# A change to a kernel

A Trainium2 kernel in Tile. Each change is traced through the code before it is run; then its result is given, and at the end why.

## The inputs

From the reference program:

~~~python
D_MODEL = 1024
BATCH = 1
SEQ = 2048
DEPTH = 1
CHUNK = 64
D_MIX = D_MODEL
M_WIDTH = D_MIX // 2
M_HEADS = 4
M_HEAD_DIM = M_WIDTH // M_HEADS
M_CONV = 4
F_WIDTH = D_MIX // 4
F_HEADS = 4
F_HEAD_DIM = F_WIDTH // F_HEADS
Q_BLOCK = 128
C_WIDTH = D_MIX - M_WIDTH - F_WIDTH
C_GROUPS = 4
C_KERNEL = 31
RMS_EPS = 1e-6
LN_EPS = 1e-5
IN_WIDTHS = (M_WIDTH, M_WIDTH, M_WIDTH, M_WIDTH, M_WIDTH, M_HEADS, M_HEADS,
             F_WIDTH, F_WIDTH, F_WIDTH, F_WIDTH, F_HEADS,
             C_WIDTH, C_WIDTH, C_WIDTH)
D_IN = 5 * M_WIDTH + 2 * M_HEADS + 4 * F_WIDTH + F_HEADS + 3 * C_WIDTH
kernel_name = "hybrid_mlstm_fox_conformer_adaln"
_first_inputs = setup_inputs
_narrow_inputs = setup_inputs
~~~

The reference program's inputs, by name, type and shape:

~~~text
x: float32 [1, 2048, 1024]
c: float32 [1, 1024]
norm_g: float32 [1, 1024]
w_ada: float32 [1, 1024, 3072]
b_ada: float32 [1, 3072]
w_in: float32 [1, 1024, 4364]
b_in: float32 [1, 4364]
m_conv_w: float32 [1, 4, 1024]
m_conv_b: float32 [1, 1024]
m_hn_g: float32 [1, 512]
c_dw_w: float32 [1, 31, 256]
c_dw_b: float32 [1, 256]
c_ln_g: float32 [1, 256]
c_ln_b: float32 [1, 256]
w_out: float32 [1, 1024, 1024]
final_g: float32 [1024]
~~~

## The kernel

This version passes the check below. Parts that the changes do not touch are left out, as marked.

~~~python
from contextlib import ExitStack
import concourse.bass as bass
import concourse.tile as tile
from concourse import mybir
from concourse.masks import make_identity
from concourse._compat import with_exitstack
F32 = mybir.dt.float32
F32R = mybir.dt.float32r
AF = mybir.ActivationFunctionType
ALU = mybir.AluOpType
AX = mybir.AxisListType
PSUM = bass.MemoryType.PSUM
DRAM = bass.MemoryType.DRAM
P = 128
S = 2048
D = 1024
KT = D // P
DIN = 4364
TB = 512
NB = S // TB
NTT = TB // P
# ... lines 22 to 24 left out
NEG = -1e30
MQ, MK, MV, MO, MZ, MI = 0, 512, 1024, 1536, 2048, 2560
FQ, FK, FV, FZ, FF = 2568, 2824, 3080, 3336, 3592
CA, CG, CZ = 3596, 3852, 4108
# ... lines 29 to 31 left out
def tile_hybrid_trunk(
# ... lines 33 to 48 left out
    w_out: bass.AP,
    final_g: bass.AP,
    out: bass.AP,
):
    nc = tc.nc
    v, s, g, pe, dma = nc.vector, nc.scalar, nc.gpsimd, nc.tensor, nc.sync
    def dram(ap, offset, pattern):
        return bass.AP(tensor=ap.tensor, offset=offset, ap=pattern)
    def rows(ap, offset, n):
        return dram(ap, offset, [[P, n], [1, P]])
    def bcast(ap, offset, n):
# ... lines 60 to 67 stand in the diff
    v_d = scratch.tile([S // P, P, H * P], F32, name="v_d")
    nb_d = scratch.tile([H, S], F32, name="nb_d")
    rr_d = scratch.tile([NB, H, TB], F32, name="rr_d")
    ir_d = scratch.tile([NB, H, TB], F32, name="ir_d")
    ident = const.tile([P, P], F32, name="ident")
    make_identity(nc, ident)
    one = const.tile([P, 1], F32, name="one")
    g.memset(one, 1.0)
# ... lines 76 to 81 left out
    gs = const.tile([P, KT], F32, name="gs")
    shift = const.tile([P, KT], F32, name="shift")
    csil = const.tile([P, KT], F32, name="csil")
    halo_m = const.tile([P, 8, 3], F32, name="halo_m")
    halo_c = const.tile([P, 2, 30], F32, name="halo_c")
    mcar = const.tile([H, 1], F32, name="mcar")
    ncar = const.tile([H, 1], F32, name="ncar")
    for t in (halo_m, halo_c, mcar, ncar):
        g.memset(t, 0.0)
    cpool = ctx.enter_context(tc.tile_pool(name="cpool", bufs=10))
    hhpool = ctx.enter_context(tc.tile_pool(name="hhpool", bufs=HHB))
    spool = ctx.enter_context(tc.tile_pool(name="spool", bufs=4))
    left1 = ExitStack()
# ... lines 95 to 101 stand in the diff
    psm = ps1.enter_context(tc.tile_pool(name="psm", bufs=3, space=PSUM))
    btok = xpool.tile([P, 268 + 1024], F32, name="btok", tag="btok", bufs=1)
    def hprep(b, pre=None):
        xts = []
        for tt in range(NTT):
            xt = xpool.tile([P, D], F32, name=f"x{b}_{tt}", tag="x", bufs=4)
            dma.dma_start(xt, x[0, b * TB + tt * P : b * TB + (tt + 1) * P, :])
            s2 = xpool.tile([P, 2], F32, name=f"s2{b}_{tt}", tag="s2", bufs=4)
            for n in range(2):
                sq = xpool.tile([P, TB], F32, name=f"sq{b}_{tt}{n}", tag="hf", bufs=2)
                s.activation(sq, xt[:, n * TB : (n + 1) * TB], AF.Square, accum_out=s2[:, n : n + 1])
            ss = xpool.tile([P, 1], F32, name=f"ss{b}_{tt}", tag="ss", bufs=4)
            v.tensor_tensor(ss, s2[:, 0:1], s2[:, 1:2], op=ALU.add)
            v.tensor_scalar(ss, ss, 1.0 / D, RMS_EPS, op0=ALU.mult, op1=ALU.add)
            g.tensor_tensor(ss, ss, nhalf[:, 0:1], op=ALU.pow)
            v.tensor_scalar(xt, xt, ss, None, op0=ALU.mult)
            xts.append(xt)
        hi, lo = [], []
        for k in range(KT):
            if pre is not None:
                pre(k)
            pt = psx.tile([P, 512], F32, name=f"xT{b}_{k}", tag="x")
            for tt in range(NTT):
                pe.transpose(pt[:, tt * P : (tt + 1) * P], xts[tt][:, k * P : (k + 1) * P], ident)
            hf = xpool.tile([P, TB], F32, name=f"hf{b}_{k}", tag="hf", bufs=2)
            s.activation(hf, pt, AF.Identity, bias=shift[:, k : k + 1], scale=gs[:, k : k + 1])
            hh = hhpool.tile([P, TB], F32R, name=f"hh{b}_{k}", tag="hh")
            hl = hpool.tile([P, TB], F32R, name=f"hl{b}_{k}", tag="hl", bufs=HLB)
            s.copy(hh, hf)
            (g if b == 0 else v).tensor_tensor(hl, hf, hh.bitcast(F32), op=ALU.subtract)
            hi.append(hh)
            lo.append(hl)
        return hi, lo
    def split_unit(name, pieces):
        width = sum(n for _, n in pieces)
        whs, wls = [], []
        for hf in range(2):
            wr = wraw.tile([P, 4, 268], F32, name=f"wr_{name}_{hf}", tag="wr")
            o = 0
            for col, n in pieces:
                dma.dma_start(
                    wr[:, :, o : o + n],
                    dram(w_in, hf * 4 * P * DIN + col, [[DIN, P], [P * DIN, 4], [1, n]]),
                )
                o += n
            wh = wsp.tile([P, 4, 268], F32R, name=f"wh_{name}_{hf}", tag="wh")
            wl = wsp.tile([P, 4, 268], F32R, name=f"wl_{name}_{hf}", tag="wl")
            s.copy(wh[:, :, 0:width], wr[:, :, 0:width])
            g.tensor_tensor(
                wl[:, :, 0:width], wr[:, :, 0:width], wh.bitcast(F32)[:, :, 0:width], op=ALU.subtract
            )
            whs.append(wh)
            wls.append(wl)
# ... lines 155 to 173 stand in the diff
    stages = []
    def prefetch():
        if upos[0] < len(useq):
            uready.append((useq[upos[0]][0], split_unit(*useq[upos[0]])))
            upos[0] += 1
    def run_stage():
        if stages:
            stages.pop(0)()
    def load_unit(name):
        if len(uready) < 2:
            prefetch()
        for _ in range(min(6, len(backlog))):
            backlog.pop(0)()
        run_stage()
        nm, w = uready.pop(0)
# ... lines 189 to 194 stand in the diff
                return psm.tile([P, 512], F32, name=name, tag="m")
        return psp.tile([P, 512], F32, name=name, tag="p")
    def mm_cm(name, w, h, m):
        ps = proj_psum(f"pc_{name}")
        cs = slice(m * P, (m + 1) * P)
        n = 0
        for k in range(KT):
            wh, wl = w[0][k // 4][:, k % 4, cs], w[1][k // 4][:, k % 4, cs]
# ... lines 203 to 208 stand in the diff
        cs = slice(tt * P, (tt + 1) * P)
        n = 0
        for k in range(KT):
            wh, wl = w[0][k // 4][:, k % 4, 0:width], w[1][k // 4][:, k % 4, 0:width]
            for a, r in ((h[0][k], wh), (h[0][k], wl), (h[1][k], wh)):
                pe.matmul(ps[:, 0:width], a[:, cs], r, start=(n == 0), stop=(n == 3 * KT - 1))
                n += 1
        return ps
    def unit_v(b, h):
        w = load_unit(f"v{b}")
        G = G2[b % 2]
        for tt in range(NTT):
            vs = spool.tile([P, H * P], F32R, name=f"vs{b}{tt}", tag="sph")
            ps = mm_tm(f"v{b}_{tt}", w, h, tt, 268)
            vf = cpool.tile([P, 542], F32, name=f"vf{b}_{tt}", tag="c")[:, 0:256]
            v.tensor_tensor(vf, ps[:, 0:256], btok[:, 0:256], op=ALU.add)
            v.tensor_tensor(
                G[:, tt, :].rearrange("p (a e) -> p a e", e=32)[:, :, 0:4],
                ps[:, 256:268].rearrange("p (a e) -> p a e", e=4),
                btok[:, 256:268].rearrange("p (a e) -> p a e", e=4),
                op=ALU.add,
            )
            vv = vf.rearrange("p (a b e) -> p a b e", b=2, e=64)
            vo = vs.rearrange("p (a b e) -> p a b e", b=2, e=128)
            hi = [vo[:, :, 0, 0:64], vo[:, :, 1, 64:128]]
            lo = [vo[:, :, 0, 64:128], vo[:, :, 1, 0:64]]
            for i in range(2):
                s.copy(hi[i], vv[:, :, i, :])
                v.tensor_tensor(lo[i], vv[:, :, i, :], hi[i].bitcast(F32), op=ALU.subtract)
            dma.dma_start(v_d[b * NTT + tt], vs.bitcast(F32))
        return G
    def gates(b, G):
# ... lines 241 to 249 left out
        for tt in range(NTT):
# ... lines 251 to 268 left out
        for cc in range(NTT):
            sl = slice(cc * P, (cc + 1) * P)
            last = cc * P + P - 1
# ... lines 272 to 284 left out
        for tt in range(NTT):
            pe.transpose(pg2[:, tt * 96 : (tt + 1) * 96], T2[:, tt * P : (tt + 1) * P], ident[0:96, 0:96])
        gc = mpool.tile([P, NTT, 96], F32, name=f"gc{b}", tag="gc", bufs=2)
        v.tensor_copy(gc, pg2[:, 0 : NTT * 96].rearrange("p (t e) -> p t e", e=96))
        return gc
    def unit_fqk(b, h, which):
        w = load_unit(f"f{which}{b}")
        dst = (q_d, k_d)[which]
        for m in range(2):
            ps = mm_cm(f"f{which}{b}_{m}", w, h, m)
            qf = cpool.tile([P, 542], F32, name=f"qf{which}{b}{m}", tag="c")[:, 0:TB]
            if which == 0:
                s.activation(qf, ps, AF.Identity, bias=colse[:, m : m + 1], scale=0.125)
            else:
                s.activation(qf, ps, AF.Identity, bias=cols[:, R_BFQ + 2 + m : R_BFQ + 3 + m])
            hi = spool.tile([P, TB], F32R, name=f"qh{which}{b}{m}", tag="sph")
            lo = spool.tile([P, TB], F32R, name=f"ql{which}{b}{m}", tag="spl")
            s.copy(hi, qf)
            v.tensor_tensor(lo, qf, hi.bitcast(F32), op=ALU.subtract)
            dma.dma_start(dst[m, 0, :, b * TB : (b + 1) * TB], hi.bitcast(F32))
            dma.dma_start(dst[m, 1, :, b * TB : (b + 1) * TB], lo.bitcast(F32))
    def silu2(name, ps, bcol, pool, tag, bufs):
        f = cpool.tile([P, 542], F32, name=f"f_{name}", tag="c")[:, 0:TB]
        s.activation(f, ps, AF.Identity, bias=cols[:, bcol : bcol + 1])
        t = cpool.tile([P, 542], F32, name=f"t_{name}", tag="c")[:, 0:TB]
        s.activation(t, ps, AF.Tanh, bias=colsh[:, bcol : bcol + 1], scale=0.5)
        o = pool.tile([P, 542], F32, name=f"o_{name}", tag=tag, bufs=bufs)[:, 0:TB]
        v.scalar_tensor_tensor(o, t, 1.0, f, op0=ALU.add, op1=ALU.mult)
        return o
    def unit_fz(b, h):
        w = load_unit(f"fz{b}")
        for m in range(2):
            if m == 1:
                run_stage()
            ps = mm_cm(f"fz{b}_{m}", w, h, m)
            o = silu2(f"fz{b}_{m}", ps, R_BFZ + m, cpool, "c", 10)
            dma.dma_start(sfz_d[m * P : (m + 1) * P, b * TB : (b + 1) * TB], o)
    def store_y(name, yv, row, b):
        hi = spool.tile([P, TB], F32R, name=f"yh_{name}", tag="sph")
        lo = spool.tile([P, TB], F32R, name=f"yl_{name}", tag="spl")
        s.copy(hi, yv)
        v.tensor_tensor(lo, yv, hi.bitcast(F32), op=ALU.subtract)
        dma.dma_start(yt_hi[row : row + P, b * TB : (b + 1) * TB], hi.bitcast(F32))
        dma.dma_start(yt_lo[row : row + P, b * TB : (b + 1) * TB], lo.bitcast(F32))
    def units_conv(b, h):
# ... lines 330 to 335 stand in the diff
            av.append(f)
# ... lines 337 to 342 stand in the diff
            u = cpool.tile([P, 542], F32, name=f"uc{b}_{m}", tag="c")
            g.tensor_copy(u[:, 0:30], halo_c[:, m, :])
            v.scalar_tensor_tensor(u[:, 30:542], t, 1.0, av[m][:, 0:TB], op0=ALU.add, op1=ALU.mult)
            g.tensor_copy(halo_c[:, m, :], u[:, TB : TB + 30])
            acc = cpool.tile([P, 542], F32, name=f"ac{b}_{m}", tag="c")[:, 0:TB]
            s.activation(acc, u[:, 0:TB], AF.Identity, bias=cols[:, R_DWB + m : R_DWB + m + 1],
                         scale=dww[:, m : m + 1])
            for j in range(1, 31):
                backlog.append(lambda acc=acc, u=u, i=2 * j + m, j=j: v.scalar_tensor_tensor(
                    acc, u[:, j : j + TB], dww[:, i : i + 1], acc, op0=ALU.mult, op1=ALU.add))
            accs.append(acc)
        return accs
# ... lines 355 to 367 stand in the diff
            for i in range(8):
                v.bn_stats(bs[:, i, 0:6], pd[:, i * 64 : (i + 1) * 64])
                v.bn_aggr(bs[:, i, 6:8], bs[:, i, 0:6])
            v.tensor_scalar(bs[:, :, 7], bs[:, :, 7], LN_EPS, None, op0=ALU.add)
            g.tensor_tensor(bs[:, :, 7], bs[:, :, 7], nhalf, op=ALU.pow)
            xt = cpool.tile([P, 542], F32, name=f"xtc{b}_{m}", tag="c")[:, 0:TB]
            xt3 = xt.rearrange("p (a e) -> p a e", e=64)
# ... lines 375 to 381 stand in the diff
            t = cpool.tile([P, 542], F32, name=f"tcv{b}_{m}", tag="c")[:, 0:TB]
            s.activation(t, px, AF.Tanh, bias=colsh[:, R_LNB + m : R_LNB + m + 1],
                         scale=colsh[:, R_LNG + m : R_LNG + m + 1])
            s.activation(xn, px, AF.Identity, bias=cols[:, R_LNB + m : R_LNB + m + 1],
# ... lines 386 to 392 stand in the diff
        g.memset(v1[:, :, :, 128:129], 1.0)
        for tt in range(NTT):
            ps = mm_tm(f"mv{b}{pr}{tt}", w, h, tt, 256)
            o = 268 + 256 * pr
            v.tensor_tensor(
                v1[:, tt, :, 0:128],
                ps[:, 0:256].rearrange("p (a e) -> p a e", e=P),
                btok[:, o : o + 256].rearrange("p (a e) -> p a e", e=P),
                op=ALU.add,
            )
        w = load_unit(f"mo{b}_{pr}")
        so = mpool.tile([P, NTT, 256], F32, name=f"so{b}{pr}", tag="so", bufs=2)
        for tt in range(NTT):
            ps = mm_tm(f"mo{b}{pr}{tt}", w, h, tt, 256)
            o = 268 + 512 + 256 * pr
            v.tensor_tensor(so[:, tt, :], ps[:, 0:256], btok[:, o : o + 256], op=ALU.add)
            s.activation(so[:, tt, :], so[:, tt, :], AF.Tanh, scale=0.5)
        g.tensor_scalar(so, so, 1.0, 0.5, op0=ALU.add, op1=ALU.mult)
        return v1, so
    def units_qk(b, h, hd):
        w = load_unit(f"qk{b}_{hd}")
        res = []
        for m in range(2):
            i = m * 4 + hd
            ps = mm_cm(f"qk{b}_{hd}_{m}", w, h, m)
            u = cpool.tile([P, 542], F32, name=f"um{b}_{hd}_{m}", tag="c")
            g.tensor_copy(u[:, 0:3], halo_m[:, i, :])
            s.activation(u[:, 3 : 3 + TB], ps, AF.Identity, bias=cols[:, R_BQK + i : R_BQK + i + 1])
            g.tensor_copy(halo_m[:, i, :], u[:, TB : TB + 3])
            acc = mpool.tile([P, TB], F32, name=f"am{b}_{hd}_{m}", tag="qk", bufs=4)
            r = R_MCW + i
            s.activation(acc, u[:, 0:TB], AF.Identity, bias=cols[:, R_MCB + i : R_MCB + i + 1],
                         scale=cols[:, r : r + 1])
            for j in range(1, 4):
                v.scalar_tensor_tensor(acc, u[:, j : j + TB], cols[:, r + 8 * j : r + 8 * j + 1], acc,
                                       op0=ALU.mult, op1=ALU.add)
            t = cpool.tile([P, 542], F32, name=f"tm{b}_{hd}_{m}", tag="c")[:, 0:TB]
            s.activation(t, acc, AF.Tanh, scale=0.5)
            v.scalar_tensor_tensor(acc, t, 1.0, acc, op0=ALU.add, op1=ALU.mult)
            res.append(acc)
        return res
    def unit_z(b, h, pr):
        w = load_unit(f"mz{b}_{pr}")
        return [silu2(f"mz{b}{pr}{m}", mm_cm(f"mz{b}{pr}{m}", w, h, m), R_BMZ + 2 * pr + m, mpool, "sz", 3)
                for m in range(2)]
    KS = float(P) ** -0.5
    def mlstm(b, hd, q, k, v1, so, z, gc):
        nm = f"{b}_{hd}"
# ... lines 441 to 445 left out
        def s0():
# ... lines 447 to 450 left out
            g.affine_select(out=E, in_=E, pattern=[[0, NTT], [1, P]], compare_op=ALU.is_ge,
                            fill=-NEG, base=0, channel_multiplier=-1)
# ... lines 453 to 473 left out
        def s1():
# ... lines 475 to 485 left out
            last = mpool.tile([P, 129], F32, name=f"car{nm}", tag=f"car{hd}", bufs=2)
# ... lines 487 to 520 left out
    def gate_row():
        gacc = xpool.tile([P, D], F32, name="gacc", tag="x", bufs=4)
        for k in range(KT):
            wt = xpool.tile([P, D], F32, name=f"wag{k}", tag="x", bufs=4)
            dma.dma_start(wt, dram(w_ada, k * P * 3 * D + 2 * D, [[3 * D, P], [1, D]]))
            if k == 0:
                v.tensor_scalar(gacc, wt, csil[:, 0:1], None, op0=ALU.mult)
            else:
                v.scalar_tensor_tensor(gacc, wt, csil[:, k : k + 1], gacc, op0=ALU.mult, op1=ALU.add)
        ones = xpool.tile([P, P], F32, name="ones", tag="hf", bufs=2)
        g.memset(ones, 1.0)
        gts = []
        for n in range(2):
            gt = hhpool.tile([P, 512], F32, name=f"gate{n}", tag="hh")
            dma.dma_start(gt, bcast(b_ada, 2 * D + n * 512, 512))
            pg = psx.tile([P, 512], F32, name=f"pt_gate{n}", tag="x")
            pe.matmul(pg, ones, gacc[:, n * 512 : (n + 1) * 512], start=True, stop=True)
            v.tensor_tensor(gt, pg, gt, op=ALU.add)
            gts.append(gt)
        return gts
    with tc.tile_pool(name="ada", bufs=4, side="right") as apool:
# ... lines 542 to 560 left out
        pt = psx.tile([P, 512], F32, name="pt_cols", tag="x")
# ... lines 562 to 582 left out
        def ada_k(j):
# ... lines 584 to 589 left out
            accs = [apool.tile([P, 2, P], F32, name=f"wacc{j}{e}", tag=f"wacc{e}", bufs=2) for e in range(2)]
# ... lines 591 to 595 left out
            acc = accs[0]
            v.tensor_tensor(acc, acc, accs[1], op=ALU.add)
            pta = psx.tile([P, 512], F32, name=f"pt_ada{j}", tag="x")
# ... lines 599 to 606 left out
            v.tensor_tensor(gs[:, j : j + 1], gs[:, j : j + 1], cols[:, R_NG + j : R_NG + j + 1], op=ALU.mult)
        h = hprep(0, ada_k)
        pt = psx.tile([P, 512], F32, name="pt_cols2", tag="x")
        pe.transpose(pt[:, R_BQK:R_END], r3, ident[0 : R_END - R_BQK, 0 : R_END - R_BQK])
        pe.transpose(pt[:, 256:318], r2, ident[0:62, 0:62])
        v.tensor_copy(cols[:, R_BQK:R_END], pt[:, R_BQK:R_END])
        v.tensor_scalar(colsh, cols, 0.5, None, op0=ALU.mult)
        v.tensor_scalar(dww, pt[:, 256:318], 0.5, None, op0=ALU.mult)
        v.tensor_scalar(colse, cols[:, R_BFQ : R_BFQ + 2], 0.125, None, op0=ALU.mult)
    right = ExitStack()
    mpool = right.enter_context(tc.tile_pool(name="mpool", bufs=2, side="right"))
    G2 = [mpool.tile([P, NTT, 96], F32, name=f"G{i}", tag=f"G{i}", bufs=1) for i in range(2)]
    T2 = mpool.tile([96, TB], F32, name="T2", tag="T2", bufs=1)
# ... lines 620 to 683 stand in the diff
        nk = qd * TB + (pr + 1) * 256
        nch = qd + 1
        for qi in range(2):
# ... lines 687 to 698 stand in the diff
                if ch == qd:
                    nb = fpool.tile([P, TB], F32, name=f"nd{nm}", tag="nd", bufs=2)
                    g.affine_select(out=nb[:, 0:Wq], in_=L["n", ch][:, 0:Wq], pattern=[[-1, Wq]],
                                    compare_op=ALU.is_ge, fill=NEG, base=t0 - ch * TB, channel_multiplier=1)
                Sb = fpool.tile([P, TB], F32, name=f"S{nm}{ch}", tag="S", bufs=12)
                v.tensor_tensor_reduce(
                    Sb[:, 0:Wq], pq[:, 0:Wq], nb[:, 0:Wq], 1.0,
                    NEG if ch == 0 else mx[:, ch - 1 : ch], ALU.add, ALU.max, mx[:, ch : ch + 1])
                Sc.append((Sb, Wq))
                yield
            v.tensor_scalar(mx[:, 4:5], mx[:, qd : qd + 1], -1.0, None, op0=ALU.mult)
            for ch, (Sb, Wq) in enumerate(Sc):
                s.activation(Sb[:, 0:Wq], Sb[:, 0:Wq], AF.Exp, bias=mx[:, 4:5], accum_out=mx[:, 8 + ch : 9 + ch])
            sm = mx[:, 8:9]
            if nch > 1:
                sm = mx[:, 5:6]
                v.reduce_sum(sm, mx[:, 8 : 8 + nch], axis=AX.X)
            v.reciprocal(mx[:, 6:7], sm)
            out_.append(([t for t, _ in Sc], mx))
    def fox_apply(qd, hp, hh, pr, L, Ps, sh):
        hd = hp * 2 + hh
        nk = qd * TB + (pr + 1) * 256
        n2 = nk // 256
        if hh == 0:
            sh["rt", pr] = fpool.tile([P, 2, P], F32, name=f"rt{qd}{hp}{pr}", tag="rt", bufs=4)
            sh["av", pr] = fpool.tile([P, 256], F32, name=f"av{qd}{hp}{pr}", tag="av", bufs=3)
# ... lines 725 to 731 stand in the diff
                kk = k2 * 2 + a
                i = 1 - a if k2 == n2 - 1 else a
                w = L["v", kk // 4][:, kk % 4, :]
                pe.matmul(pa[:, 0:256], w, th[:, i, :], start=(kk == 0), stop=False)
                pe.matmul(pa[:, 0:256], w, tl[:, i, :], start=False, stop=(kk == nk // P - 1))
# ... lines 737 to 743 stand in the diff
                    if diag and a == 1 and qi == 0:
# ... lines 745 to 752 stand in the diff
                g.memset(th.bitcast(F32)[:, 0, 0:P], 0.0)
                g.memset(tl.bitcast(F32)[:, 0, 0:P], 0.0)
            s.copy(f(th), f(pt))
            v.tensor_tensor(f(tl), f(pt), f(th.bitcast(F32)), op=ALU.subtract)
            pend.append((k2, th, tl))
            if len(pend) > 2:
                av(*pend.pop(0))
            yield
        while pend:
            av(*pend.pop(0))
            yield
        r0, r1 = (0, 64) if hh == 0 else (64, 0)
        lo = fpool.tile([P, 256], F32, name=f"lo{qd}{hd}{pr}", tag="lo", bufs=2)
# ... lines 766 to 807 stand in the diff
                v.tensor_tensor(xt[:, ns], po, xt[:, ns], op=ALU.add)
                sq = opool.tile([P, TB], F32, name=f"sqo{nm}{n}", tag="sq", bufs=1)
                s.activation(sq, xt[:, ns], AF.Square, accum_out=s2[:, n : n + 1])
            ss = opool.tile([P, 1], F32, name=f"sso{nm}", tag="ss", bufs=3)
            v.tensor_tensor(ss, s2[:, 0:1], s2[:, 1:2], op=ALU.add)
            v.tensor_scalar(ss, ss, 1.0 / D, RMS_EPS, op0=ALU.mult, op1=ALU.add)
# ... lines 814 to 892 stand in the diff
HLB = 9
_INS = ['x', 'c', 'norm_g', 'w_ada', 'b_ada', 'w_in', 'b_in', 'm_conv_w', 'm_conv_b', 'm_hn_g',
        'c_dw_w', 'c_dw_b', 'c_ln_g', 'c_ln_b', 'w_out', 'final_g']
_OUTS = [((1, 2048, 1024), 'float32')]
def kernel(**inputs):
    import numpy as _np
    import concourse.bacc as _bacc
    import concourse.tile as _tile
    from concourse import mybir as _mybir
    from concourse.bass_utils import run_bass_kernel_spmd as _run
    nc = _bacc.Bacc("TRN2", target_bir_lowering=False, num_devices=1)
    arrays, args = {}, []
    for name in _INS:
        a = _np.ascontiguousarray(inputs[name])
        arrays[f"in_{name}_dram"] = a
        args.append(nc.dram_tensor(f"in_{name}_dram", a.shape, _mybir.dt.from_np(a.dtype), kind="ExternalInput").ap())
    for i, (shape, dtype) in enumerate(_OUTS):
        dt = _mybir.dt.from_np(_np.dtype(dtype))
        args.append(nc.dram_tensor(f"out_{i}_dram", shape, dt, kind="ExternalOutput").ap())
# ... lines 912 to 916 left out
~~~

## The check

Each version is built for the chip and then run in the instruction-level simulator with its race detector on. The run must end, and the outputs must be finite and agree with the reference within bounds. A version can fail by a data race, a semaphore race, a deadlock, NaN or inf, wrong values, a read of memory that it has not written, or a refusal by the build. The simulator fills memory that was never written with NaN and refuses most reads of bytes that still belong to an earlier tile. Tile gives a tile its slot at its first write; tiles of one tag take their slots in the order in which the code first writes them, while other ready work may be reordered; a deadlock over slots is found when the kernel is built.

## Change 1, to the kernel above

~~~diff
--- before.py
+++ after.py
@@ -60,8 +60,8 @@
         return dram(ap, offset, [[0, P], [1, n]])
     const = ctx.enter_context(tc.tile_pool(name="const", bufs=1))
     scratch = ctx.enter_context(tc.tile_pool(name="scratch", bufs=1, space=DRAM))
-    yt_hi = scratch.tile([6 * P, S], F32, name="yt_hi")
-    yt_lo = scratch.tile([6 * P, S], F32, name="yt_lo")
+    yt_hi = scratch.tile([8 * P, S], F32, name="yt_hi")
+    yt_lo = scratch.tile([8 * P, S], F32, name="yt_lo")
     sfz_d = scratch.tile([2 * P, S], F32, name="sfz_d")
     q_d = scratch.tile([2, 2, P, S], F32, name="q_d")
     k_d = scratch.tile([2, 2, P, S], F32, name="k_d")
@@ -95,7 +95,8 @@
     wraw = left1.enter_context(tc.tile_pool(name="wraw", bufs=2))
     wsp = left1.enter_context(tc.tile_pool(name="wsp", bufs=3))
     hpool = left1.enter_context(tc.tile_pool(name="hpool", bufs=1))
-    xpool = left1.enter_context(tc.tile_pool(name="xpool", bufs=2))
+    left2 = ExitStack()
+    xpool = left2.enter_context(tc.tile_pool(name="xpool", bufs=2))
     ps1 = ExitStack()
     psp = ps1.enter_context(tc.tile_pool(name="psp", bufs=3, space=PSUM))
     psx = ps1.enter_context(tc.tile_pool(name="psx", bufs=2, space=PSUM))
@@ -155,19 +156,21 @@
         return whs, wls
     useq = []
     for b in range(NB):
+        conv = [(f"ca{b}", [(CA, 256)]), (f"cg{b}", [(CG, 256)])]
+        fin = [(f"fz{b}", [(FZ, 256)]), (f"f0{b}", [(FQ, 256)]), (f"f1{b}", [(FK, 256)])]
+        cz = [(f"cz{b}", [(CZ, 256)])]
+        ml = []
+        for pr in range(2):
+            ml.append((f"mv{b}_{pr}", [(MV + 256 * pr, 256)]))
+            ml.append((f"mo{b}_{pr}", [(MO + 256 * pr, 256)]))
+            for hd in (2 * pr, 2 * pr + 1):
+                ml.append((f"qk{b}_{hd}", [(MQ + P * hd, P), (MK + P * hd, P)]))
+            ml.append((f"mz{b}_{pr}", [(MZ + 256 * pr, 256)]))
         useq.append((f"v{b}", [(FV, 256), (MI, 8), (FF, 4)]))
-        useq.append((f"ca{b}", [(CA, 256)]))
-        useq.append((f"cg{b}", [(CG, 256)]))
-        for pr in range(2):
-            useq.append((f"mv{b}_{pr}", [(MV + 256 * pr, 256)]))
-            useq.append((f"mo{b}_{pr}", [(MO + 256 * pr, 256)]))
-            for hd in (2 * pr, 2 * pr + 1):
-                useq.append((f"qk{b}_{hd}", [(MQ + P * hd, P), (MK + P * hd, P)]))
-            useq.append((f"mz{b}_{pr}", [(MZ + 256 * pr, 256)]))
-        useq.append((f"fz{b}", [(FZ, 256)]))
-        useq.append((f"cz{b}", [(CZ, 256)]))
-        useq.append((f"f0{b}", [(FQ, 256)]))
-        useq.append((f"f1{b}", [(FK, 256)]))
+        if b < NB - 1:
+            useq += conv + ml + fin[:1] + cz + fin[1:]
+        else:
+            useq += ml + conv + fin + cz
     upos = [0]
     uready = []
     backlog = []
@@ -189,6 +192,13 @@
         assert nm == name
         return w
     early = [1] * 3 + [0] * 3
+    bg = []
+    def bg_step():
+        if bg:
+            bg[1] += bg[2]
+            while bg[1] >= 1.0 - 1e-9:
+                bg[1] -= 1.0
+                next(bg[0], None)
     def proj_psum(name):
         if early:
             if early.pop():
@@ -203,6 +213,7 @@
             for a, r in ((wh, h[0][k]), (wh, h[1][k]), (wl, h[0][k])):
                 pe.matmul(ps, a, r, start=(n == 0), stop=(n == 3 * KT - 1))
                 n += 1
+            bg_step()
         return ps
     def mm_tm(name, w, h, tt, width):
         ps = proj_psum(f"pt_{name}")
@@ -330,6 +341,8 @@
         wa = load_unit(f"ca{b}")
         av = []
         for m in range(2):
+            if m == 1:
+                run_stage()
             ps = mm_cm(f"ca{b}_{m}", wa, h, m)
             f = cpool.tile([P, 542], F32, name=f"ca{b}_{m}", tag="c")
             s.activation(f[:, 0:TB], ps, AF.Identity, bias=cols[:, R_BCA + m : R_BCA + m + 1])
@@ -337,6 +350,8 @@
         wg = load_unit(f"cg{b}")
         accs = []
         for m in range(2):
+            if m == 1:
+                run_stage()
             ps = mm_cm(f"cg{b}_{m}", wg, h, m)
             t = cpool.tile([P, 542], F32, name=f"tg{b}_{m}", tag="c")[:, 0:TB]
             s.activation(t, ps, AF.Tanh, bias=colsh[:, R_BCA + 2 + m : R_BCA + 3 + m], scale=0.5)
@@ -355,13 +370,14 @@
     def conv_fin(b, h, accs):
         while backlog:
             backlog.pop(0)()
+        cpp, cpt = (psx, "x") if b < NB - 1 else (psp, "p")
         wz = load_unit(f"cz{b}")
         for m in range(2):
             if m == 1:
                 run_stage()
             ps = mm_cm(f"cz{b}_{m}", wz, h, m)
             cz = silu2(f"cz{b}_{m}", ps, R_BCA + 4 + m, cpool, "c", 10)
-            pd = psx.tile([P, 512], F32, name=f"pd{b}_{m}", tag="x")
+            pd = cpp.tile([P, 512], F32, name=f"pd{b}_{m}", tag=cpt)
             for tt in range(NTT):
                 pe.transpose(pd[:, tt * P : (tt + 1) * P], accs[m][:, tt * P : (tt + 1) * P], ident)
             bs = cpool.tile([P, 8, 8], F32, name=f"bs{b}_{m}", tag="bs", bufs=2)
@@ -375,7 +391,7 @@
             v.tensor_tensor(xt3, pd.rearrange("p (a e) -> p a e", e=64),
                             bs[:, :, 6:7].to_broadcast([P, 8, 64]), op=ALU.subtract)
             v.tensor_tensor(xt3, xt3, bs[:, :, 7:8].to_broadcast([P, 8, 64]), op=ALU.mult)
-            px = psx.tile([P, 512], F32, name=f"px{b}_{m}", tag="x")
+            px = cpp.tile([P, 512], F32, name=f"px{b}_{m}", tag=cpt)
             for tt in range(NTT):
                 pe.transpose(px[:, tt * P : (tt + 1) * P], xt[:, tt * P : (tt + 1) * P], ident)
             xn = cpool.tile([P, 542], F32, name=f"xnc{b}_{m}", tag="c")[:, 0:TB]
@@ -386,7 +402,7 @@
                          scale=cols[:, R_LNG + m : R_LNG + m + 1])
             v.scalar_tensor_tensor(xn, t, 1.0, xn, op0=ALU.add, op1=ALU.mult)
             v.scalar_tensor_tensor(xn, xn, 0.25, cz, op0=ALU.mult, op1=ALU.mult)
-            store_y(f"c{b}_{m}", xn, 4 * P + m * P, b)
+            store_y(f"c{b}_{m}", xn, 6 * P + m * P, b)
     def units_vo(b, h, pr):
         w = load_unit(f"mv{b}_{pr}")
         v1 = mpool.tile([P, NTT, 2, 129], F32, name=f"v1{b}{pr}", tag="v1", bufs=2)
@@ -620,64 +636,20 @@
     carry = [mpool.tile([P, 129], F32, name=f"car{i}", tag=f"car{i}", bufs=2) for i in range(H)]
     for t in G2 + [T2] + carry:
         g.memset(t, 0.0)
-    for b in range(NB):
-        gc = gates(b, unit_v(b, h))
-        accs = units_conv(b, h)
-        for pr in range(2):
-            v1, so = units_vo(b, h, pr)
-            qks = [units_qk(b, h, 2 * pr + j) for j in range(2)]
-            z = unit_z(b, h, pr)
-            ml = [mlstm(b, 2 * pr + j, *qks[j], v1, so, z[j], gc) for j in range(2)]
-            for st2 in zip(*ml):
-                stages.append(lambda st2=st2: [f() for f in st2])
-        unit_fz(b, h)
-        if b == NB - 1:
-            gate_b = gate_row()
-        conv_fin(b, h, accs)
-        hn = hprep(b + 1) if b + 1 < NB else None
-        unit_fqk(b, h, 0)
-        unit_fqk(b, h, 1)
-        h = hn
-    while stages:
-        stages.pop(0)()
-    ps1.close()
-    left1.close()
-    right.close()
-    fpool = ctx.enter_context(tc.tile_pool(name="fpool", bufs=2))
-    opool = ctx.enter_context(tc.tile_pool(name="opool", bufs=2))
-    wpool = ctx.enter_context(tc.tile_pool(name="wpool", bufs=1, side="right"))
-    pss = ctx.enter_context(tc.tile_pool(name="pss", bufs=2, space=PSUM))
-    pst = ctx.enter_context(tc.tile_pool(name="pst", bufs=2, space=PSUM))
-    psa = ctx.enter_context(tc.tile_pool(name="psa", bufs=2, space=PSUM))
-    pso = ctx.enter_context(tc.tile_pool(name="pso", bufs=2, space=PSUM))
-    fg = wpool.tile([P, D], F32, name="fg")
     wo_hi, wo_lo = [], []
-    def prep_out(k):
-        if k == 0:
-            dma.dma_start(fg, bcast(final_g, 0, D))
-        wr = opool.tile([P, D], F32, name=f"wor{k}", tag="x")
-        dma.dma_start(wr, w_out[0, k * P : (k + 1) * P, :])
-        for n in range(2):
-            ns = slice(n * 512, (n + 1) * 512)
-            v.tensor_tensor(wr[:, ns], wr[:, ns], gate_b[n], op=ALU.mult)
-        wh = wpool.tile([P, D], F32R, name=f"woh{k}")
-        wl = wpool.tile([P, D], F32R, name=f"wol{k}")
-        s.copy(wh, wr)
-        v.tensor_tensor(wl, wr, wh.bitcast(F32), op=ALU.subtract)
-        wo_hi.append(wh)
-        wo_lo.append(wl)
     def fox_loads(qd, hp, hh, dst):
         hd = hp * 2 + hh
+        kvp, kvt = env["kv"]
         for e in range(2):
-            t = hhpool.tile([P, TB], F32R, name=f"q{qd}{hd}{e}", tag="hh")
+            t = kvp.tile([P, TB], F32R, name=f"q{qd}{hd}{e}", tag=kvt)
             dma.dma_start(t.bitcast(F32), dram(q_d, ((hp * 2 + e) * P + hh * 64) * S + qd * TB, [[0, 2], [S, 64], [1, TB]]))
             dst["q", e] = t
         for ch in range(qd + 1):
-            nt = cpool.tile([P, 542], F32, name=f"n{qd}{hd}{ch}", tag="c")[:, 0:TB]
+            nt = env["n"].tile([P, 542], F32, name=f"n{qd}{hd}{ch}", tag="c")[:, 0:TB]
             dma.dma_start(nt, dram(nb_d, hd * S + ch * TB, [[0, P], [1, TB]]))
-            kt = hhpool.tile([P, TB], F32R, name=f"k{qd}{hd}{ch}", tag="hh")
+            kt = kvp.tile([P, TB], F32R, name=f"k{qd}{hd}{ch}", tag=kvt)
             dma.dma_start(kt.bitcast(F32), dram(k_d, (hp * 2 * P + hh * 64) * S + ch * TB, [[P * S, 2], [S, 64], [1, TB]]))
-            vt = hhpool.tile([P, TB], F32R, name=f"v{qd}{hd}{ch}", tag="hh").rearrange("p (t e) -> p t e", e=P)
+            vt = kvp.tile([P, TB], F32R, name=f"v{qd}{hd}{ch}", tag=kvt).rearrange("p (t e) -> p t e", e=P)
             dma.dma_start(vt.bitcast(F32), v_d[ch * NTT : (ch + 1) * NTT, :, hd * P : (hd + 1) * P].rearrange("t p e -> p t e"))
             dst["n", ch], dst["k", ch], dst["v", ch] = nt, kt, vt
     def fox_scores(qd, hd, pr, L, out_):
@@ -687,12 +659,12 @@
             t0 = qd * TB + pr * 256 + qi * P
             nm = f"{qd}{hd}{pr}{qi}"
             qs = slice(pr * 256 + qi * P, pr * 256 + (qi + 1) * P)
-            mx = fpool.tile([P, 16], F32, name=f"mx{nm}", tag="mx", bufs=6)
+            mx = fpool.tile([P, 16], F32, name=f"mx{nm}", tag="mx", bufs=MXB)
             Sc = []
             for ch in range(nch):
                 W = min(TB, nk - ch * TB)
                 Wq = W if ch < qd else W - P * (1 - qi)
-                pq = pss.tile([P, 512], F32, name=f"pq{nm}{ch}", tag="s")
+                pq = env["pq"][0].tile([P, 512], F32, name=f"pq{nm}{ch}", tag=env["pq"][1])
                 pe.matmul(pq[:, 0:W], L["q", 0][:, qs], L["k", ch][:, 0:W], start=True, stop=False)
                 pe.matmul(pq[:, 0:W], L["q", 1][:, qs], L["k", ch][:, 0:W], start=False, stop=True)
                 nb = L["n", ch]
@@ -725,7 +697,7 @@
         rt, yr = sh["rt", pr], sh["av", pr]
         for qi in range(2):
             v.tensor_copy(rt[:, qi, hh * 64 : (hh + 1) * 64], Ps[qi][1][:, 6:7].to_broadcast([P, 64]))
-        pa = psa.tile([P, 512], F32, name=f"pa{qd}{hd}{pr}", tag="a")
+        pa = env["pa"][0].tile([P, 512], F32, name=f"pa{qd}{hd}{pr}", tag=env["pa"][1])
         pend = []
         def av(k2, th, tl):
             for a in range(2):
@@ -737,7 +709,7 @@
         for k2 in range(n2):
             diag = k2 == n2 - 1
             nm = f"{qd}{hd}{pr}{k2}"
-            pt = pst.tile([P, 2, 256], F32, name=f"ptr{nm}", tag="t")
+            pt = env["pt"][0].tile([P, 512], F32, name=f"ptr{nm}", tag=env["pt"][1]).rearrange("p (a e) -> p a e", e=256)
             for a in range(2):
                 i = 1 - a if diag else a
                 for qi in range(2):
@@ -745,8 +717,8 @@
                         continue
                     kk = (k2 * 2 + a) * P
                     pe.transpose(pt[:, i, qi * P : (qi + 1) * P], Ps[qi][0][kk // TB][:, kk % TB : kk % TB + P], ident)
-            th = fpool.tile([P, 2, 256], F32R, name=f"th{nm}", tag="th", bufs=3)
-            tl = fpool.tile([P, 2, 256], F32R, name=f"tl{nm}", tag="tl", bufs=3)
+            th = spool.tile([P, TB], F32R, name=f"th{nm}", tag="sph").rearrange("p (a e) -> p a e", e=256)
+            tl = spool.tile([P, TB], F32R, name=f"tl{nm}", tag="spl").rearrange("p (a e) -> p a e", e=256)
             o = P if diag else 0
             f = lambda t: t.rearrange("p a e -> p (a e)")[:, o:512]
             if diag:
@@ -766,42 +738,98 @@
         s.copy(lo[r0 : r0 + 64, :], pa[r1 : r1 + 64, 0:256])
         v.tensor_tensor(yr[r0 : r0 + 64, :], pa[r0 : r0 + 64, 0:256], lo[r0 : r0 + 64, :], op=ALU.add)
         if hh == 1:
-            pb = psa.tile([P, 512], F32, name=f"pb{qd}{hp}{pr}", tag="a")
+            pb = env["pa"][0].tile([P, 512], F32, name=f"pb{qd}{hp}{pr}", tag=env["pa"][1])
             for qi in range(2):
                 pe.matmul(pb[:, qi * P : (qi + 1) * P], rt[:, qi, :], ident, start=True, stop=True)
             v.scalar_tensor_tensor(yr, pb[:, 0:256], 0.5, yr, op0=ALU.mult, op1=ALU.mult)
             v.tensor_tensor(yr, yr, sh["z"][:, pr * 256 : (pr + 1) * 256], op=ALU.mult)
-            if pr == 0:
-                sh["y"] = (spool.tile([P, TB], F32R, name=f"ybh{qd}{hp}", tag="sph"),
-                           spool.tile([P, TB], F32R, name=f"ybl{qd}{hp}", tag="spl"))
-            ps_ = slice(pr * 256, (pr + 1) * 256)
-            yh, yl = sh["y"][0][:, ps_], sh["y"][1][:, ps_]
+            yh = spool.tile([P, TB], F32R, name=f"ybh{qd}{hp}{pr}", tag="sph")[:, 0:256]
+            yl = spool.tile([P, TB], F32R, name=f"ybl{qd}{hp}{pr}", tag="spl")[:, 0:256]
             s.copy(yh, yr)
             v.tensor_tensor(yl, yr, yh.bitcast(F32), op=ALU.subtract)
-            ybs[qd, pr, hp] = (yh, yl)
-    ybs = {}
+            r, t0 = (4 + hp) * P, qd * TB + pr * 256
+            dma.dma_start(yt_hi[r : r + P, t0 : t0 + 256], yh.bitcast(F32))
+            dma.dma_start(yt_lo[r : r + P, t0 : t0 + 256], yl.bitcast(F32))
+    env = {}
+    L, SH = {}, {}
+    DEPTH = (4, 2, 1, 1)
+    def fox_run(items):
+        nst = [2 * (it[0] + 1) for it in items]
+        gens, ress = {}, {}
+        nload = [0]
+        def loads(i):
+            qd, hp, hh, pr = items[i]
+            if pr == 0:
+                L[qd, hp, hh] = {}
+                fox_loads(qd, hp, hh, L[qd, hp, hh])
+                if hh == 0:
+                    z = env["n"].tile([P, 542], F32, name=f"sfz{qd}{hp}", tag="c")[:, 0:TB]
+                    dma.dma_start(z, sfz_d[hp * P : (hp + 1) * P, qd * TB : (qd + 1) * TB])
+                    SH[qd, hp] = {"z": z}
+        def advance(i):
+            while nload[0] < len(items) and nload[0] <= i + 2:
+                loads(nload[0])
+                nload[0] += 1
+            if i < len(items) and i not in gens:
+                qd, hp, hh, pr = items[i]
+                ress[i] = []
+                gens[i] = fox_scores(qd, hp * 2 + hh, pr, L[qd, hp, hh], ress[i])
+        advance(0)
+        for _ in gens[0]:
+            yield
+        cur = 1
+        for i, (qd, hp, hh, pr) in enumerate(items):
+            nB = qd * 2 + pr + 3
+            todo = 0
+            last = min(i + DEPTH[qd], len(items) - 1)
+            advance(last)
+            for n in range(cur, last + 1):
+                advance(n)
+                todo += nst[n]
+            a = 0.0
+            for _ in fox_apply(qd, hp, hh, pr, L[qd, hp, hh], ress[i], SH[qd, hp]):
+                a += todo / nB
+                while a >= 1.0 - 1e-9:
+                    a -= 1.0
+                    while cur <= last and next(gens[cur], 1) == 1:
+                        cur += 1
+                yield
+            while cur <= last:
+                for _ in gens[cur]:
+                    pass
+                cur += 1
+    def fox_items(qds):
+        return [(qd, hp, hh, pr) for qd in qds for hp in range(2) for hh in range(2) for pr in range(2)]
+    def prep_out(k, wp, stage):
+        wr = stage(k)
+        dma.dma_start(wr, w_out[0, k * P : (k + 1) * P, :])
+        for n in range(2):
+            ns = slice(n * 512, (n + 1) * 512)
+            g.tensor_tensor(wr[:, ns], wr[:, ns], gate_b[n], op=ALU.mult)
+        wh = wp.tile([P, D], F32R, name=f"woh{k}")
+        wl = wp.tile([P, D], F32R, name=f"wol{k}")
+        s.copy(wh, wr)
+        g.tensor_tensor(wl, wr, wh.bitcast(F32), op=ALU.subtract)
+        wo_hi.append(wh)
+        wo_lo.append(wl)
     def outproj(qd):
         for tt in range(NTT):
             t0 = qd * TB + tt * P
             nm = f"{qd}{tt}"
             yts = []
             for e, src in ((0, yt_hi), (1, yt_lo)):
-                ya = opool.tile([P, 6, P], F32R, name=f"ya{nm}{e}", tag=f"ya{e}", bufs=2)
-                dma.dma_start(ya.bitcast(F32), dram(src, t0, [[S, P], [P * S, 6], [1, P]]))
+                ya = opool.tile([P, KT, P], F32R, name=f"ya{nm}{e}", tag=f"ya{e}", bufs=2)
+                dma.dma_start(ya.bitcast(F32), dram(src, t0, [[S, P], [P * S, KT], [1, P]]))
                 yts.append(ya)
             xt = opool.tile([P, D], F32, name=f"xo{nm}", tag="x")
             dma.dma_start(xt, x[0, t0 : t0 + P, :])
-            def lhs(k, e):
-                if 4 <= k < 6:
-                    return ybs[qd, tt // 2, k - 4][e][:, (tt % 2) * P : (tt % 2 + 1) * P]
-                return yts[e][:, k if k < 4 else k - 2, :]
             s2 = opool.tile([P, 2], F32, name=f"s2o{nm}", tag="s2", bufs=3)
             for n in range(2):
                 ns = slice(n * 512, (n + 1) * 512)
                 po = pso.tile([P, 512], F32, name=f"po{nm}{n}", tag="o")
                 i = 0
-                for k in (0, 1, 2, 3, 6, 7, 4, 5):
-                    for a, w in ((lhs(k, 0), wo_hi[k]), (lhs(k, 0), wo_lo[k]), (lhs(k, 1), wo_hi[k])):
+                for k in range(KT):
+                    for a, w in ((yts[0][:, k], wo_hi[k]), (yts[0][:, k], wo_lo[k]), (yts[1][:, k], wo_hi[k])):
                         pe.matmul(po, a, w[:, ns], start=(i == 0), stop=(i == 3 * KT - 1))
                         i += 1
                     yield
@@ -814,79 +842,81 @@
             g.tensor_tensor(ss, ss, nhalf[:, 0:1], op=ALU.pow)
             v.scalar_tensor_tensor(xt, xt, ss, fg, op0=ALU.mult, op1=ALU.mult)
             dma.dma_start(out[0, t0 : t0 + P, :], xt)
-    items = [(qd, hp, hh, pr) for qd in range(NB) for hp in range(2) for hh in range(2) for pr in range(2)]
-    L, SH = {}, {}
-    def loads(i):
-        if i < len(items):
-            qd, hp, hh, pr = items[i]
-            if pr == 0:
-                L[qd, hp, hh] = {}
-                fox_loads(qd, hp, hh, L[qd, hp, hh])
-                if hh == 0:
-                    z = cpool.tile([P, 542], F32, name=f"sfz{qd}{hp}", tag="c")[:, 0:TB]
-                    dma.dma_start(z, sfz_d[hp * P : (hp + 1) * P, qd * TB : (qd + 1) * TB])
-                    SH[qd, hp] = {"z": z}
-    def scores(i):
-        res = []
-        if i >= len(items):
-            return iter(()), res
-        qd, hp, hh, pr = items[i]
-        return fox_scores(qd, hp * 2 + hh, pr, L[qd, hp, hh], res), res
-    DEPTH = (4, 2, 1, 1)
-    nst = [2 * (it[0] + 1) for it in items]
-    gens, ress = {}, {}
-    nload = [0]
-    def advance(i):
-        while nload[0] < len(items) and nload[0] <= i + 2:
-            loads(nload[0])
-            nload[0] += 1
-        if i < len(items) and i not in gens:
-            gens[i], ress[i] = scores(i)
-    advance(0)
-    for _ in gens[0]:
+    for b in range(NB):
+        gc = gates(b, unit_v(b, h))
+        if b < NB - 1:
+            accs = units_conv(b, h)
+        for pr in range(2):
+            v1, so = units_vo(b, h, pr)
+            qks = [units_qk(b, h, 2 * pr + j) for j in range(2)]
+            z = unit_z(b, h, pr)
+            ml = [mlstm(b, 2 * pr + j, *qks[j], v1, so, z[j], gc) for j in range(2)]
+            for st2 in zip(*ml):
+                stages.append(lambda st2=st2: [f() for f in st2])
+            if b == NB - 1 and pr == 0:
+                gate_b = gate_row()
+        if b < NB - 1:
+            unit_fz(b, h)
+            conv_fin(b, h, accs)
+            hn = hprep(b + 1)
+            unit_fqk(b, h, 0)
+            unit_fqk(b, h, 1)
+            h = hn
+    accs = units_conv(b, h)
+    while stages:
+        stages.pop(0)()
+    right.close()
+    left2.close()
+    late = ExitStack()
+    kvpool = late.enter_context(tc.tile_pool(name="kvpool", bufs=8))
+    npool = late.enter_context(tc.tile_pool(name="npool", bufs=6))
+    wpool1 = ctx.enter_context(tc.tile_pool(name="wpool1", bufs=1, side="right"))
+    fpool = ctx.enter_context(tc.tile_pool(name="fpool", bufs=2, side="right"))
+    env.update(kv=(kvpool, "kv"), n=npool, pq=(psm, "m"), pt=(psm, "m"), pa=(psx, "x"))
+    fg = wpool1.tile([P, D], F32, name="fg")
+    dma.dma_start(fg, bcast(final_g, 0, D))
+    run_a = fox_run(fox_items((0, 1)))
+    bg += [run_a, 0.0, BGR]
+    unit_fz(b, h)
+    unit_fqk(b, h, 0)
+    for k in range(2):
+        prep_out(k, wpool1, lambda k: wraw.tile([P, 4 * 268], F32, name=f"wor{k}", tag="wr")[:, 0:D])
+    unit_fqk(b, h, 1)
+    conv_fin(b, h, accs)
+    for _ in run_a:
         pass
-    cur = [1]
-    fill = []
-    fill_left = [0]
-    credit = 0.0
-    for i, (qd, hp, hh, pr) in enumerate(items):
-        nB = qd * 2 + pr + 3
-        if i < KT:
-            prep_out(i)
-        todo = 0
-        last = min(i + DEPTH[qd], len(items) - 1)
-        advance(last)
-        for n in range(cur[0], last + 1):
-            advance(n)
-            todo += nst[n]
-        nF = 0
-        if fill:
-            left = sum(items[n][0] * 2 + items[n][3] + 3 for n in range(i, (qd + 1) * 8))
-            nF = fill_left[0] * nB / left
-        a = f = 0.0
-        for _ in fox_apply(qd, hp, hh, pr, L[qd, hp, hh], ress[i], SH[qd, hp]):
-            a += todo / nB
-            f += nF / nB
-            while a >= 1.0 - 1e-9:
-                a -= 1.0
-                while cur[0] <= last and next(gens[cur[0]], 1) == 1:
-                    cur[0] += 1
-            while f >= 1.0 - 1e-9:
-                if next(fill[0], 1) is None:
-                    fill_left[0] -= 1
+    ps1.close()
+    late.close()
+    left1.close()
+    opool = ctx.enter_context(tc.tile_pool(name="opool", bufs=2))
+    wpool = ctx.enter_context(tc.tile_pool(name="wpool", bufs=1))
+    pss = ctx.enter_context(tc.tile_pool(name="pss", bufs=2, space=PSUM))
+    pst = ctx.enter_context(tc.tile_pool(name="pst", bufs=2, space=PSUM))
+    psa = ctx.enter_context(tc.tile_pool(name="psa", bufs=2, space=PSUM))
+    pso = ctx.enter_context(tc.tile_pool(name="pso", bufs=2, space=PSUM))
+    env.update(kv=(hhpool, "hh"), n=cpool, pq=(pss, "s"), pt=(pst, "t"), pa=(psa, "a"))
+    done = [0, 1]
+    def fillers():
+        for qd in range(NB):
+            while qd not in done:
+                yield 0
+            yield from outproj(qd)
+    fill = fillers()
+    for k in range(2, KT):
+        prep_out(k, wpool, lambda k: opool.tile([P, D], F32, name=f"wor{k}", tag="x"))
+    f = 0.0
+    for qd in (2, 3):
+        for _ in fox_run(fox_items((qd,))):
+            f += FR
+            while f >= 1.0:
                 f -= 1.0
-        while cur[0] <= last:
-            for _ in gens[cur[0]]:
-                pass
-            cur[0] += 1
-        if i % 8 == 7:
-            if fill:
-                for _ in fill.pop(0):
-                    pass
-            fill.append(outproj(qd))
-            fill_left[0] = NTT * 16
-    for _ in fill.pop(0):
+                next(fill)
+        done.append(qd)
+    for _ in fill:
         pass
+MXB = 6
+BGR = 1.0
+FR = 1.2
 WAB = 7
 CAJ = 4
 HHB = 14
~~~

### Trace

**Step 1, hunks in order.**
- `yt_hi`/`yt_lo` grow from 6 to 8 row blocks.
- `xpool` moves to the new stack `left2`.
- `useq` is reordered for b=3: v, ml, conv, fz, f0, f1, cz.
- `bg_step` is added and runs once per k in `mm_cm`.
- `units_conv` gains `run_stage` calls. `conv_fin` uses `psp` for b=3 and stores at row 6P.
- The old main loop moves down. `prep_out` is rewritten to run on `g`.
- `fox_loads` takes its pools from `env`. `mx` gets bufs=MXB (6).
- `pq`, `pt` and `pa` take pool and tag from `env`.
- `th`/`tl` move to `spool` tags sph/spl (4 slots).
- Fox y is stored to yt rows 4 and 5 per `pr`. `fox_run` is new, and `outproj` reads all 8 blocks.
- The tail opens `kvpool` (8), `npool` (6), `wpool1` and `fpool`, and sets `pq=(psm,"m"), pt=(psm,"m"), pa=(psx,"x")` for qd 0 and 1. The final pools follow.

**Step 2, rows of yt.** Before, conv was at 4P and read as `k - 2` for k=6,7. Now conv is at 6P+mP, fox at `(4 + hp) * P`, and the pattern `[P * S, KT]` reads block k against `wo_hi[k]`. Each block has one writer, and the w_out order is kept.

**Step 3, unit order.** For b=3 the calls are unit_v, vo/qk/z twice, `units_conv`, `unit_fz`, `unit_fqk` 0, `unit_fqk` 1, `conv_fin`. The list is v, ml, ca, cg, fz, f0, f1, cz. `assert nm == name` holds. For b<3 the list is conv, ml, fz, cz, f0, f1, and the calls match.

**Step 4, names and operands.** `gate_b` is set at b=3, pr=0, before `prep_out`. `fpool` is bound before `run_a` is first advanced. `g.tensor_tensor` in `prep_out` touches only SBUF (`wr`, `gate_b`, `wh`, `wl`), so the Trainium skill's PSUM bar on GpSimd (PSUM page) is not met. `wraw.tile([P, 4 * 268])` has the same size as the other wr tiles. PSUM while ps1 is open is 3+2+3 = 8 banks.

**Step 5, kv slots.** Does `kvpool` with 8 slots starve? Heads of qd 0 need 4 tiles and heads of qd 1 need 6. Scores of item 4 run inside apply 0: head 0's q0, q1, k are free after item 1's scores, so head 2's q0, q1, k fit. Scores of item 8 run inside apply 4: only the v tiles of heads 2 and 3 are held, and 6 are left for 6. Scores of item 10 run inside apply 6: v of head 3 and two v of head 4 are held, and five are left, which covers q0, q1, k0, v0, k1. The last, item 14 inside apply 12, sees two v tiles of head 6 held. No cycle.

**Step 6, n slots.** The first six tiles are n0, z0, n1, n2, z1, n3. n0 goes free after item 1's scores and z0 after apply 3. At item 10 the held tiles are z1, z2 and head 5's two. This fits in 6.

**Step 7, th/tl.** At most three are pending (`len(pend) > 2`) out of 4, and `qh` or `ybh` is short-lived. Nothing closes a loop there.

**Step 8, S, mx and the shared tag m.** The `Sb` line is unchanged: `tag="S", bufs=12`. An item of qd 0 writes 2 S tiles, an item of qd 1 writes 4 (2 qi × 2 ch). `DEPTH[0]` = 4, so at i the scores of item i+4 are emitted.

First trip, i=0: items 1 to 4 are scored. mx tiles of items 1, 2, 3 fill 6, and item 4's two `pq` sit in m. One m slot is left, and the rt copies at the start of apply 1 free mx without touching PSUM. This moves.

i=5: S held by items 6, 7, 8 is 2+2+4 = 8, plus item 5's 2. Item 9 writes 4. The first two fit, and the third comes after `pt` k2=1, the last read of item 5's S. This moves as well.

i=6: item 6 has n2=1, so its S are free after its only `pt`. Items 7, 8, 9 hold 2+4+4 = 10, leaving 2. Item 10 = (1,0,1,0) needs 4. Its third and fourth S must wait for item 7's S. `while cur <= last: for _ in gens[cur]` finishes item 10's emission before apply 7, so cur becomes 11.

**Step 9, is the wait harmless at i=7?** Item 7 = (0,1,1,1): nk=512, n2=2, nB=4, last=11, todo=nst[11]=4, so one score step follows each yield. The order of first writes in tag m is:
- pq10-1, pq10-2, pq10-3, pq10-4
- pt7 k2=0
- pq11-1
- pt7 k2=1

Apply 7's rt copies free item 7's mx, so pq10-1 and pq10-2 are consumed into the last 2 free S slots. pq10-3 and pq10-4 stay in m, since `v.tensor_tensor_reduce(Sb...)` has no slot. pt7 k2=0 takes the third m slot, is read into th/tl, and frees it. pq11-1 is next in code order and takes it. Its reduce also needs an S slot, behind item 10's. All 3 slots of m are now held.

pt7 k2=1 is next. It needs an m slot. Item 7's two S tiles cannot be freed before it: with k2=1, kk=256 for a=0 reads both `Ps[0]` and `Ps[1]`, and kk=384 reads `Ps[1]`.

The cycle: reduce of pq10-3 waits for an S slot; the S slot waits for item 7's release; that waits for the transposes of pt7 k2=1; they wait for an m slot; every m slot waits for a reduce that needs S.

**Step 10, can reordering avoid it?** Reordering ready work does not help, because within tag m pq11-1 must be written before pt7 k2=1, and within tag S item 10's third comes before later ones. Items 8 and 9 hold their 8 S tiles until applies 8 and 9, later still. Interleaving with `mm_cm` through BGR changes nothing, since those use `psp`, and the sequence inside `run_a` is fixed. In the earlier code `pq` had `pss` "s" (2) and `pt` had `pst` "t" (2): pq10-3 and pq10-4 filled "s", and pt7 k2=1 still had a "t" slot. The shared tag removes that escape.

**Step 11, remaining places.** `pa`/`pb` in `psx` (2 slots) do not depend on S beyond `th`. The SBUF total cannot be formed, since parts of `mpool`, `const` and other pools are left out. The later loop for qd 2 and 3 uses separate tags again, with 14 hh slots against 10 per head plus freed q/k.

**Step 12, weighing.** One fault stands: a slot cycle between S (12) and m (3) at apply 7, present on every schedule that keeps tag order. It would be found when the kernel is built. A refusal for space is possible but unsupported. The forecast is a deadlock.

Verdict before the run: it deadlocks (chance of passing: 8 in 100).

### Result

The version deadlocked.

~~~text
DeadlockException: Deadlock detected!
Tile v111_9648 (needed by I-9649, InstDMACopy from kernel.py::653) is waiting for a slot of tag 'kv' of pool 'kvpool' (bufs=8); all of that tag's slots are held by k110_9640, k111_9646, q110_9634, q111_9636, v030_9256, v100_9479, v101_9485, v110_9642.
Tile sfz11_9847 (needed by I-9848, InstDMACopy from kernel.py::767) is waiting for a slot of tag 'c' of pool 'npool' (bufs=6); all of that tag's slots are held by n110_9638, n111_9644, n120_9835, n121_9841, sfz01_9246, sfz10_9487.
Tile S11010_9910 (needed by I-9911, InstCustomDveAnt from kernel.py::676) is waiting for a slot of tag 'S' of pool 'fpool' (bufs=12); all of that tag's slots are held by S03100_9585, S03110_9612, S10000_9669, S10001_9685, S10010_9728, S10011_9737, S10100_9762, S10101_9784, S10110_9802, S10111_9818, S11000_9866, S11001_9882.
Tile nd1111_10003 (needed by I-10004, InstTensorScalarAffineSelect from kernel.py::673) is waiting for a slot of tag 'nd' of pool 'fpool' (bufs=2); all of that tag's slots are held by nd1101_9915, nd1110_9960.
Tile ptr0311_9947 (needed by I-9948, InstMatmult from kernel.py::719) is waiting for a slot of tag 'm' of pool 'psm' (bufs=3); all of that tag's slots are held by pq11010_9907, pq11011_9912, pq11100_9939.
Tile wor4_11036 (needed by I-11037, InstDMACopy from kernel.py::805) is waiting for a slot of tag 'x' of pool 'opool' (bufs=2); all of that tag's slots are held by wor2_11020, wor3_11028.
Tile k211_11104 (needed by I-11105, InstDMACopy from kernel.py::651) is waiting for a slot of tag 'hh' of pool 'hhpool' (bufs=14); all of that tag's slots are held by gate0_8124, gate1_8129, k200_11074, k201_11080, k202_11086, k210_11098, q200_11068, q201_11070, q210_11092, q211_11094, v200_11076, v201_11082, v202_11088, v210_11100.
Tile pq20002_11139 (needed by I-11140, InstMatmult from kernel.py::668) is waiting for a slot of tag 's' of pool 'pss' (bufs=2); all of that tag's slots are held by pq20000_11115, pq20001_11131.
[cut]
~~~

## Why change 1 failed

Another version passed the same check. Against the failing version (the hunks that bear on the fault; 4 others are left out):

~~~diff
--- before.py
+++ after.py
@@ -752,24 +758,19 @@
             dma.dma_start(yt_lo[r : r + P, t0 : t0 + 256], yl.bitcast(F32))
     env = {}
     L, SH = {}, {}
-    DEPTH = (4, 2, 1, 1)
-    def fox_run(items):
+    DEPTH = (2, 2, 1, 1)
+    def fox_run(items, on_item=lambda i: None):
         nst = [2 * (it[0] + 1) for it in items]
         gens, ress = {}, {}
-        nload = [0]
-        def loads(i):
-            qd, hp, hh, pr = items[i]
-            if pr == 0:
-                L[qd, hp, hh] = {}
-                fox_loads(qd, hp, hh, L[qd, hp, hh])
-                if hh == 0:
-                    z = env["n"].tile([P, 542], F32, name=f"sfz{qd}{hp}", tag="c")[:, 0:TB]
-                    dma.dma_start(z, sfz_d[hp * P : (hp + 1) * P, qd * TB : (qd + 1) * TB])
-                    SH[qd, hp] = {"z": z}
+        nqk, nv = [0], [0]
+        def load(n, part, i):
+            while n[0] < len(items) and n[0] <= i:
+                qd, hp, hh, pr = items[n[0]]
+                if pr == 0:
+                    part(qd, hp * 2 + hh, L.setdefault((qd, hp, hh), {}))
+                n[0] += 1
         def advance(i):
-            while nload[0] < len(items) and nload[0] <= i + 2:
-                loads(nload[0])
-                nload[0] += 1
+            load(nqk, fox_load_qk, i + env["ahead"])
             if i < len(items) and i not in gens:
                 qd, hp, hh, pr = items[i]
                 ress[i] = []
@@ -872,7 +875,7 @@
     npool = late.enter_context(tc.tile_pool(name="npool", bufs=6))
     wpool1 = ctx.enter_context(tc.tile_pool(name="wpool1", bufs=1, side="right"))
     fpool = ctx.enter_context(tc.tile_pool(name="fpool", bufs=2, side="right"))
-    env.update(kv=(kvpool, "kv"), n=npool, pq=(psm, "m"), pt=(psm, "m"), pa=(psx, "x"))
+    env.update(ahead=0, kv=(kvpool, "kv"), n=npool, pq=(psm, "m"), pt=(psm, "m"), pa=(psx, "x"))
     fg = wpool1.tile([P, D], F32, name="fg")
     dma.dma_start(fg, bcast(final_g, 0, D))
     run_a = fox_run(fox_items((0, 1)))
~~~

Two tags block each other. With `DEPTH = (4, 2, 1, 1)`, applying item 6 already emits all scores of item 10. Tag `S` has 12 slots. Item 7 holds 2 (S03100, S03110), items 8 and 9 hold 4 each, and item 10 gets its first two, S11000 and S11001. S11010 waits. Its products pq11010 and pq11011 therefore stay in `psm` tag `m`, and pq11100 of item 11, emitted after the first yield of apply 7, takes the third slot. ptr0311, the second transpose tile of item 7, then finds no slot, although its transposes are the last reads that would free S03100 and S03110. The rule, as the check states it, is that tiles of one tag are first written in code order, so ptr0311 cannot pass pq11100. The waits on `nd`, `opool` `x`, `hh` and `s` are likely followers. So are v111 and sfz11, since item 10's q and k tiles are already held.

The repair's `DEPTH = (2, 2, 1, 1)` cures it: apply 7 reaches only item 9, needing 2 + 4 + 4 = 10 slots, and apply 8 needs 12. Products can then drain, although `pq=(psm, "m"), pt=(psm, "m")` remains. The kernel before the change had the same depth and 12 `S` slots, but `pq` used `pss` and `pt` used `pst`, so waiting products could not block transposes.

On a chip. The build stops while the instructions are being ordered, so no program exists and nothing reaches a chip.

The trace in hindsight. The forecast was right. Step 9 decided it: its two held item 10 products, the item 11 product and the blocked second transpose tile are pq11010, pq11011, pq11100 and ptr0311. Step 5's "five are left, which covers q0, q1, k0, v0, k1" matches the `kv` holders.

Step 6 is false at "the held tiles are z1, z2 and head 5's two": advancing to item 10 loads through item 12, so n120 and n121 are held too, six in all, and sfz11 waits as a follower. Step 8 at i=5 leaves out `mx`: items 6, 7 and 8 fill its six slots, so item 9's reduces also wait for the rt copies of apply 6. Step 11's "14 hh slots against 10 per head" omits gate0 and gate1, which hold two until `prep_out` ends.

The result settles that the build reaches ordering without a space refusal.

To carry over. When a change puts run-ahead products and the transposes that retire older items on one PSUM tag, count the products that can be stuck waiting for the downstream tag, here `S`, and check that a slot remains for the transpose that frees it.
